# A change to a kernel

A Trainium2 kernel in Tile. Each change is traced through the code before it is run; then its result is given, and at the end why.

## The inputs

From the reference program:

~~~python
D_MODEL = 1024
BATCH = 1
SEQ = 1024
DEPTH = 2
GRID_W = 64
CTX_LEN = 256
N_MIXERS = 2
EPS = 1e-6
S5_GC = 16
S5_G = D_MODEL // S5_GC
S5_P = 64
MLA_H = 16
MLA_NOPE = 64
MLA_ROPE = 32
MLA_V = 64
MLA_QL = D_MODEL // 2
MLA_KVL = D_MODEL // 4
MLA_QK = MLA_NOPE + MLA_ROPE
ROPE_BASE = 10000.0
Q_BLOCK = 128
FFN_HIDDEN = ((8 * D_MODEL + 3 * 256 - 1) // (3 * 256)) * 256
kernel_name = 'hybrid_s5_mla_adaln_prefix_trunk'
_drawn_inputs = setup_inputs
def setup_inputs(seed: int = 0) -> dict:
    key = jax.random.key(seed)
    ks = iter(jax.random.split(key, 64))
    f32 = jnp.float32
    D = D_MODEL
    NA = (DEPTH + 1) // 2
    NB = DEPTH // 2
    def nrm(shape, scale):
        return jax.random.normal(next(ks), shape, f32) * scale
    n = jnp.arange(S5_P, dtype=f32)
    return {
        'x': nrm((BATCH, SEQ, D), 1.0),
        'c': nrm((BATCH, D), 1.0),
        'ctx': nrm((BATCH, CTX_LEN, D), 1.0),
        'c_ctx': nrm((D,), 1.0),
        'mod_w': nrm((DEPTH, D, 6 * D), 0.5 * D ** -0.5),
        'mod_b': nrm((DEPTH, 6 * D), 0.02),
        'norm_mix': 1.0 + nrm((DEPTH, D), 0.02),
        'norm_ffn': 1.0 + nrm((DEPTH, D), 0.02),
        'ffn_w_in': nrm((DEPTH, D, 2 * FFN_HIDDEN), D ** -0.5),
        'ffn_w_out': nrm((DEPTH, FFN_HIDDEN, D), FFN_HIDDEN ** -0.5),
        's5_w_in': nrm((NA, D, D), D ** -0.5),
        's5_A_re': -0.5 + nrm((NA, 2, S5_G, S5_P), 0.01),
        's5_A_im': math.pi * n + nrm((NA, 2, S5_G, S5_P), 0.01),
        's5_log_step': jax.random.uniform(next(ks), (NA, 2, S5_G), f32, math.log(1e-3), math.log(1e-1)),
        's5_B_re': nrm((NA, 2, S5_G, S5_P, S5_GC), (2 * S5_GC) ** -0.5),
        's5_B_im': nrm((NA, 2, S5_G, S5_P, S5_GC), (2 * S5_GC) ** -0.5),
        's5_C_re': nrm((NA, 2, S5_G, S5_GC, S5_P), S5_P ** -0.5),
        's5_C_im': nrm((NA, 2, S5_G, S5_GC, S5_P), S5_P ** -0.5),
        's5_D': nrm((NA, D), 1.0),
        's5_w_glu': nrm((NA, D, 2 * D), D ** -0.5),
        's5_w_out': nrm((NA, D, D), D ** -0.5),
        'mla_w_in': nrm((NB, D, MLA_QL + MLA_KVL + MLA_ROPE), D ** -0.5),
        'mla_q_a_norm': 1.0 + nrm((NB, MLA_QL), 0.02),
        'mla_kv_a_norm': 1.0 + nrm((NB, MLA_KVL), 0.02),
        'mla_w_q_b': nrm((NB, MLA_QL, MLA_H * MLA_QK), MLA_QL ** -0.5),
        'mla_w_kv_b': nrm((NB, MLA_KVL, MLA_H * (MLA_NOPE + MLA_V)), MLA_KVL ** -0.5),
        'mla_q_norm': 1.0 + nrm((NB, MLA_QK), 0.02),
        'mla_k_norm': 1.0 + nrm((NB, MLA_QK), 0.02),
        'mla_w_o': nrm((NB, MLA_H * MLA_V, D), (MLA_H * MLA_V) ** -0.5),
    }
def setup_inputs(seed=0):
    import zlib
    import numpy as np
    out = dict(_drawn_inputs(seed))
    spreads = {}
    factors = {'ctx': 7.948,
     'c_ctx': 3.31,
     'norm_mix': 8.0,
     'norm_ffn': 6.52,
     's5_A_re': 8.0,
     's5_A_im': 3.028,
     's5_log_step': 3.649,
     's5_B_re': 4.44,
     's5_B_im': 4.391,
     's5_C_re': 4.298,
     's5_C_im': 4.118,
     'mla_q_a_norm': 8.0,
     'mla_kv_a_norm': 8.0,
     'mla_w_q_b': 2.831,
     'mla_q_norm': 8.0,
     'mla_k_norm': 8.0}
    for name, (base, spread) in spreads.items():
        noise = np.random.default_rng([zlib.crc32(name.encode()), seed]).standard_normal(out[name].shape)
        drawn = base * np.exp(spread * noise) if base else spread * noise
        out[name] = __import__('jax').numpy.asarray(drawn.astype(out[name].dtype))
    for name, factor in factors.items():
        out[name] = (out[name] * factor).astype(out[name].dtype)
    return out
~~~

## The kernel

This version passes the check below. Parts that the changes do not touch are left out, as marked.

~~~python
import math
import numpy as np
import concourse.bass as bass
import concourse.tile as tile
from concourse import mybir
F32 = mybir.dt.float32
F32R = mybir.dt.float32r
I32 = mybir.dt.int32
AF = mybir.ActivationFunctionType
ALU = mybir.AluOpType
AX = mybir.AxisListType
PSUM = bass.MemoryType.PSUM
DRAM = bass.MemoryType.DRAM
D = 1024
SEQ = 1024
CTX = 256
TB = 8
JC = CTX // TB
JL = SEQ // TB
J = JC + JL
# ... lines 21 to 25 left out
C16 = 16
# ... lines 27 to 58 left out
def _constants():
# ... lines 60 to 86 left out
    sg = np.ones((128, 3), np.float32)
# ... lines 88 to 92 left out
def _prepare(inp):
# ... lines 94 to 99 left out
    cc = np.stack([a["c"][0], a["c_ctx"]])
    o["cc"] = cc
    o["cT"] = cc.reshape(2, 8, 128).transpose(2, 1, 0).reshape(128, 16)
    mw = a["mod_w"]
# ... lines 104 to 122 left out
    cr, ci = (a[n][0].transpose(3, 1, 0, 2) for n in ("s5_C_re", "s5_C_im"))
# ... lines 124 to 151 left out
def trunk(tc, I, out, dbg=None):
# ... lines 153 to 166 left out
    V, S, Q, T, D_ = (Engine(*e) for e in zip("VSQTD", (nc.vector, nc.scalar, nc.gpsimd, nc.tensor, nc.sync)))
    dma = D_.dma_start
    def mul(o, a, b, e=V):
        e.tensor_tensor(o, a, b, op=ALU.mult)
    def add(o, a, b, e=V):
# ... lines 172 to 174 left out
    def ts(o, a, s1, s2, o0, o1, e=V):
        e.tensor_scalar(o, a, s1, s2, op0=o0, op1=o1)
    def copy(o, a):
        S.activation(o, a, AF.Copy)
    def gather(o, a):
        Q.dma_start(o, a, accum_op=ALU.add)
    def split(h, l, x):
        S.activation(h, x, AF.Copy)
        V.tensor_tensor(l, x, h.bitcast(F32), op=ALU.subtract)
# ... lines 184 to 188 left out
    def pool(name, bufs=1, side="left", space=None):
        kw = {} if space is None else {"space": space}
        cm = tc.tile_pool(name=name, bufs=bufs, side=side, reuse_waits="tile", **kw)
        p = cm.__enter__()
        opened.append((p, cm))
        return p
    def close(*ps):
        for p in ps:
            i = [k for k, (q, _) in enumerate(opened) if q is p][0]
            opened.pop(i)[1].__exit__(None, None, None)
# ... lines 199 to 207 left out
    def psA(n=2):
        return pp.tile([128, 2, 512], F32, name="psA", tag="psA", bufs=n)
    def psG():
        return psA(4)
    nB = [3]
    def psB(n=None):
        return pp.tile([128, 512], F32, name="psB", tag="psB", bufs=n or nB[0])
# ... lines 215 to 219 left out
    class Weights:
        def __init__(self, specs, ahead=4, raws=3, scratch=None, raw=None):
            self.specs, self.ahead, self.raws, self.scratch, self.raw = specs, ahead, raws, scratch, raw or wraw
# ... lines 223 to 226 left out
        def load(self):
            while len(self.loaded) < len(self.specs):
                aps, n = self.specs[len(self.loaded)]
                if self.held + len(aps) > self.raws:
# ... lines 231 to 233 left out
                for ap in aps:
                    ts_.append(self.raw(len(self.loaded)))
                    dma(ts_[-1][:, :n * 128], ap)
                self.loaded.append(ts_)
        def emit(self):
# ... lines 239 to 248 left out
            w = x.shape[-1]
            split(o[:, 0, :w], o[:, 1, :w], x)
# ... lines 251 to 254 left out
            self.ready.append(o)
        def quarters(self, s, w):
            return [t[:, k * w:k * w + w] for t in self.loaded[s] for k in range(2)]
        def combined(self, s, j, w):
            a11, a12, a21, a22 = self.quarters(s, w)
            if j == 0:
                self.s1, self.s2 = (self.scratch()[:, :w] for _ in range(2))
# ... lines 262 to 271 left out
        def take(self):
            while len(self.ready) < 1 + self.ahead and self.pos < len(self.items):
                self.emit()
            return self.ready.pop(0)
        def whole(self, n):
            return [self.take() for _ in range(-(-n // 4))]
    def weights(specs):
        ws, ns = Weights([((ap,), n) for ap, n in specs]), iter(specs)
        return lambda: ws.whole(next(ns)[1])
    def mm3(outs, w, xs, nk, ks=None):
        for k in range(nk) if ks is None else ks:
            wk = slice(k % 4 * 128, k % 4 * 128 + 128)
            for i, (wpart, part) in enumerate(((1, 0), (0, 1), (0, 0))):
                for n, o in enumerate(outs):
                    T.matmul(o, w[k // 4][:, wpart, wk], xs(k, n)[part],
                             start=(k == 0 and i == 0), stop=(k == nk - 1 and i == 2))
    deferred = []
    def const(name, w, p=cp):
        t = p.tile([128, w], F32, name=name)
        if p is cp:
            deferred.append((t, I[name]))
        else:
            dma(t, I[name])
        return t
    def load_consts():
        for t, ap in deferred:
            dma(t, ap)
        deferred.clear()
# ... lines 300 to 317 left out
    def mod_gain(l, half):
        i = (1 if half == 0 else 4) * 8
        n = 2 * l + half
        V.scalar_tensor_tensor(amul[:, n], modv[l][:, i:i + 8, :], 1.0,
                               gn[:, n * 8:n * 8 + 8, None].to_broadcast([128, 8, 2]),
                               op0=ALU.add, op1=ALU.mult)
    def mshift(l, half, ft, v):
        return modv[l][:, (0 if half == 0 else 24) + ft, v:v + 1]
    def mgate(l, half, ft, v):
        return modv[l][:, (16 if half == 0 else 40) + ft, v:v + 1]
    def single(pst):
        while True:
            t = pst()
            for n in range(t.shape[1]):
                yield t[:, n]
    def square(o, x):
        S.activation(o, x, AF.Square)
    def rstd_of(acc, dim, ncol, nsub, pst, r=None):
        w = ncol // nsub
        for n, o in zip(range(nsub), single(pst)):
            a = acc[:, n * w:n * w + w]
            T.matmul(o[:, :w], ones, a, start=True, stop=True)
            S.activation(a, o[:, :w], AF.Sqrt, bias=eps, scale=1.0 / dim)
        r = acc if r is None else r
        V.reciprocal(r, acc)
        return r
    def halves(t):
        return t.rearrange("p (n w) -> p n w", n=2)
    def psN():
        return psB(8).rearrange("p (n w) -> p n w", n=1)
    behind_of = []
    def modnorm(p, xs, ncol, nsub, ranges, l, half, put, pst, nb=3, spare=None, order=range(8)):
        acc = spare[0] if spare else p.tile([128, ncol], F32, name="acc", tag="nacc", bufs=1)
        if behind_of:
            V.tensor_copy(acc[:, 0:1], behind_of.pop())
        for f in range(8):
            if f == 0:
                square(acc, xs[0])
            else:
                sq = spare[f] if spare else p.tile([128, ncol], F32, name="sq", tag="ns", bufs=nb)
                square(sq, xs[f])
                add(acc, acc, sq, Q)
            if f % 2:
                yield
        r = rstd_of(acc, D, ncol, nsub, pst, spare and spare[1])
        yield
        for ft in order:
            t = xs[ft] if spare else p.tile([128, ncol], F32, name="nt", tag="ns", bufs=nb)
            mul(t, xs[ft], r, (V, Q)[ft // 4])
            for view, v in ranges:
                S.activation(view(t), view(t), AF.Identity, bias=mshift(l, half, ft, v),
                             scale=amul[:, 2 * l + half, ft, v:v + 1])
            put(ft, t)
            yield
    def put_split(h, new):
        def put(ft, t):
            h.append(new())
            split(h[-1][:, 0], h[-1][:, 1], t)
        return put
    def put_seven(p, h, new, w):
        first = {}
        def put(ft, t):
            if ft < 4:
                first[ft] = t
                return
            a = first.pop(ft - 4)
# ... lines 384 to 390 left out
            for k, b in ((0, halves(a)), (2, halves(t)), (4, c)):
                n = b.shape[1]
                split(o[:, k:k + n, 0], o[:, k:k + n, 1], b)
            h.append(o)
        return put
    SEVEN = (0, 2, 4, 6, 5, 1, 3)
    def step(g, n=1):
        for _ in range(n):
            if g is not None:
                next(g, None)
    def mixed(t):
        return t.rearrange("p (t j) -> p t j", j=J)
    R0 = ((lambda t: mixed(t)[:, :, 0:JC], 1), (lambda t: mixed(t)[:, :, JC:J], 0))
    RL = ((lambda t: t, 0),)
    def hl_of(tiles, w):
        return lambda k, n: (tiles[k][:, 0, n * w:n * w + w], tiles[k][:, 1, n * w:n * w + w])
    ubd = [dp.tile([TB, C16, 8, J], F32, name=f"ub{f}") for f in range(8)]
    ybd = [dp.tile([128, TOK], F32, name=f"yb{f}") for f in range(8)]
    ktd = [dp.tile([4, 32, 240], F32, name=f"kd{f}") for f in range(16)]
    xld = dp.tile([128, 8, SEQ], F32, name="xld")
    qd = dp.tile([HEADS, 2, 128, 512], F32, name="qd")
    kd = dp.tile([HEADS, 128, TOK], F32, name="kdr")
    vd = dp.tile([HEADS, 128, 10, 64], F32, name="vd")
    rkd = dp.tile([8, 2, TOK], F32, name="rkd")
# ... lines 415 to 421 stand in the diff
    f8 = sp.tile([128, GD], F32, name="f8")
    bp = [sp.tile([128, TB, GD], F32, name=n) for n in ("bpr", "bpi")]
    cpw = [sp.tile([128, TB, GD], F32, name=n) for n in ("cpr", "cpi")]
    bb1 = sp.tile([128, GD + 1, C16], F32, name="bb1")
    bb2 = sp.tile([128, GD, C16], F32, name="bb2")
    sg = const("sg", 3)
    def frac(o, y, n):
        ts(n, y, MAGIC, MAGIC, ALU.add, ALU.subtract)
        sub(o, y, n)
    def trig(c, s, f, a, scale=TWO_PI_DOWN):
        S.activation(a, f, AF.Abs)
        S.activation(s, f, AF.Sin, scale=scale)
        S.activation(c, a, AF.Sin, scale=-TWO_PI_DOWN, bias=hpi)
    def mod_first(st):
        cT = st.tile([128, 8, 2], F32, name="cT")
        dma(cT.rearrange("p a b -> p (a b)"), I["cT"])
# ... lines 438 to 457 stand in the diff
        add(modv[0][:, 0:16, :].rearrange("p (n q) v -> p q n v", q=4),
            pt.rearrange("p (q n r) -> p q n r", q=4, n=4)[:, :, :, 0:2],
            modb[:, 0:16, None].rearrange("p (n q) v -> p q n v", q=4).to_broadcast([128, 4, 4, 2]))
        mod_gain(0, 0)
    def discretise(st):
        W = GD
        def small(name, dt=F32):
            return st.tile([128, W], dt, name=name)
        are, aim, ls = small("are"), small("aim"), small("ls")
        for t, n in ((are, "are"), (aim, "aim"), (ls, "ls")):
            dma(t, I[n])
        t1, t2, t3 = small("t1"), small("t2"), small("t3")
        dt_ = small("dt")
        ni = small("ni", I32)
        def tanh_exp(o, x):
            S.activation(t1, x, AF.Tanh, scale=0.5)
            ts(t2, t1, -1.0, 1.0, ALU.mult, ALU.add)
            V.reciprocal(t2, t2)
            ts(t1, t1, 1.0, 1.0, ALU.mult, ALU.add)
            mul(o, t1, t2)
        ts(t3, ls, LOG2E, MAGIC, ALU.mult, ALU.add)
        ts(t3, t3, MAGIC, -126.0, ALU.subtract, ALU.max)
        ts(t3, t3, 127.0, 0.0, ALU.min, ALU.add)
        V.scalar_tensor_tensor(dt_, t3, -LN2_HI, ls, op0=ALU.mult, op1=ALU.add)
        V.scalar_tensor_tensor(dt_, t3, -LN2_LO, dt_, op0=ALU.mult, op1=ALU.add)
        tanh_exp(dt_, dt_)
        ts(t3, t3, 127.0, 8388608.0, ALU.add, ALU.mult)
        V.tensor_copy(ni, t3)
        mul(dt_, dt_, ni.bitcast(F32))
        la = small("la")
        S.activation(la, are, AF.Abs)
        mag = small("mag")
        V.scalar_tensor_tensor(t3, la, -1.0, dt_, op0=ALU.mult, op1=ALU.mult)
        tanh_exp(mag, t3)
        ph = small("ph")
        mul(ph, aim, dt_)
        ts(ph, ph, INV_2PI, 0.0, ALU.mult, ALU.add)
        frac(ph, ph, t1)
        cs, sn = small("cs"), small("sn")
        trig(cs, sn, ph, t1)
        pr = st.tile([128, 9, W], F32, name="pr")
        pi = st.tile([128, 9, W], F32, name="pi")
# ... lines 500 to 506 left out
        ts(t2, ph, 8.0, 0.0, ALU.mult, ALU.add)
        frac(f8, t2, t1)
        c8, s8 = small("c8"), small("s8")
        trig(c8, s8, f8, t1)
        m1 = st.tile([128, 8, W], F32, name="m1")
        m3_ = st.tile([128, 8, W], F32, name="m3")
        for a in (1, 2, 4):
            ar_ = pr[:, a:a + 1].to_broadcast([128, a, W])
            ai_ = pi[:, a:a + 1].to_broadcast([128, a, W])
# ... lines 516 to 524 left out
            return t.rearrange("p t (r d) -> p t r d", d=2)[:, :, :, d]
        c8b = c8[:, None, :].to_broadcast([128, 8, W])
        s8b = s8[:, None, :].to_broadcast([128, 8, W])
        for o, (x1, x2), op in ((bp[0], (pr, pi), ALU.add), (bp[1], (pi, pr), ALU.subtract)):
            mul(m1, x1[:, 0:8], c8b)
            mul(m3_, x2[:, 0:8], s8b)
            V.tensor_tensor(by_d(o, 0), by_d(m1, 0)[:, ::-1], by_d(m3_, 0)[:, ::-1], op=op)
            V.tensor_tensor(by_d(o, 1), by_d(m1, 1), by_d(m3_, 1), op=op)
# ... lines 533 to 539 stand in the diff
        V.reciprocal(den, den)
        ts(t1, pr[:, 1], 1.0, 0.0, ALU.subtract, ALU.add)
        mul(t2, t1, la)
        mul(cr, pi[:, 1], li)
        sub(cr, cr, t2)
        mul(cr, cr, den)
        mul(t2, pi[:, 1], la)
        mul(ci, t1, li)
# ... lines 548 to 559 stand in the diff
            cib = ci[:, g0:g0 + gh, None].to_broadcast([128, gh, C16])
            o1, o2 = bb1[:, g0:g0 + gh], bb2[:, g0:g0 + gh]
            mul(o1, b1, crb)
            mul(tb, b2, cib)
            add(o1, o1, tb)
# ... lines 565 to 586 stand in the diff
    def w_in_mod(xc, f, e):
        t = xc[:, f]
        for view, v in R0:
            a, b = amul[:, 0, f, v:v + 1], mshift(0, 0, f, v)
            if e is S:
# ... lines 592 to 654 stand in the diff
            gather(o, a)
        owed.clear()
    def stack(k, name, p_, x1, x2, e, p, nb):
        k0 = 4 * k
        def pw(t):
            return t.rearrange("p t g -> p g t")[:, k0:k0 + 4, :, None].to_broadcast(sh)
        def cf(t):
            return t[:, :, None, :].to_broadcast(sh)
        u = ge.tile(sh, F32, name="su", tag="su" + name, bufs=1 if e is Q else 2)
        a = p.tile(sh, F32, name=name, tag=name, bufs=nb)
        mul(a, pw(p_[0]), cf(x1), e)
        mul(u, pw(p_[1]), cf(x2), e)
        if e is Q:
            add(a, a, u, e)
        else:
            owed.append((a.rearrange("p g t c -> p (g t c)"), u.rearrange("p g t c -> p (g t c)")))
        return a.rearrange("p g t c -> p g (t c)")
    def stack_in(k):
        k0 = 4 * k
# ... lines 674 to 683 stand in the diff
    def turned(k):
        bs, (cs, c1) = sbs.pop(k), scs[k]
        q, half = k // 2, k % 2
        if half == 0:
            pks[q] = psB()
        pk = pks[q]
# ... lines 690 to 696 stand in the diff
        for gi in range(2):
            s = 2 * half + gi
            o = pk[32 * s:32 * s + 32]
            def b2(d):
                kk = 4 * k + 2 * gi + d
                return bb1[:, kk:kk + 2, :].rearrange("p a b -> p (a b)")
            for d, oc, c0 in ((0, 128, 0), (1, 0, 16)):
                T.matmul(o[:, oc:oc + 112], b2(d), cs[:, 2 * gi + d, c0:c0 + 112], start=True, stop=True,
                         tile_position=(0, 32 * s))
            for d in range(2):
                T.matmul(o[:, 112:128], b2(d), c1[:, 2 * gi + d, :], start=d == 0, stop=d == 1,
                         tile_position=(0, 32 * s))
        bts[k] = bt
    def lag_out(q):
        kt = gp.tile([128, 240], F32, name="kt", bufs=1)
        pk = pks.pop(q)
        copy(kt[:, :112], pk[:, :112])
        copy(kt[:, 128:240], pk[:, 128:240])
        V.scalar_tensor_tensor(kt[:, 112:128], dmask, dk[:, q:q + 1], pk[:, 112:128], op0=ALU.mult, op1=ALU.add)
        dma(ktd[q].rearrange("s c k -> (s c) k"), kt)
    def lag_in(q):
        mt = gp.tile([128, 4, 128], F32, name="mt", bufs=3)
        for t in range(TB):
            dma(mt[16 * t:16 * t + 16],
                ktd[q][:, 0:16, 16 * (7 - t):16 * (7 - t) + 128].rearrange("g c k -> c g k"))
        mts[q] = mt
    def load_u(ft):
        ug = gp.tile([128, 8, JX], F32, name="ug")
        dma(ug[:, :, :J], ubd[ft].rearrange("t c g j -> (t c) g j"))
        return ug
# ... lines 727 to 733 stand in the diff
        return t.rearrange("p g (d j) -> p g d j", d=2)[:, :, :, :J]
    def turns_in(t):
        return pairs(t)
    def turns_out(t):
        return pairs(t[:, :, :2 * JX])
    def tables_a(n):
        def flat(t):
            return t[:, :2 * sht[2]].rearrange("p (a b) -> p a b", a=2)[:, :, :2 * JX]
        ty = flat(wp.tile([128, 1024], F32, name="ty", tag="wr"))
        tn = flat(wp.tile([128, 1024], F32, name="tn", tag="wb", bufs=6))
        for i in range(4):
            l = slice((i % 2) * JX, (i % 2) * JX + JX)
            S.activation(ty[:, i // 2, l], idx[:, l], AF.Copy, scale=f8[:, 4 * n + i:4 * n + i + 1])
        S.activation(tn, ty, AF.Identity, bias=magic)
        tys[n] = ty, tn
    def tables_b(n):
        ty, tn = tys[n]
        V.scalar_tensor_tensor(ty, tn, MAGIC, ty, op0=ALU.subtract, op1=ALU.subtract)
    def tables_c(n):
        ty, tn = tys.pop(n)
        tcs = gp.tile(sht, F32, name="tcs", bufs=4)
# ... lines 755 to 795 stand in the diff
        for sw in range(2):
            v = psA()
            for i in range(4):
                d = i % 2
                T.matmul(v[:, i // 2, d * J:d * J + J], bt[:, i, 64 * sw:64 * sw + 128],
                         ug[:, (2 * n + i // 2) % 8, d:d + J], start=True, stop=True)
            va.append(v)
        return va
    def in_turn(n, va):
        pq = []
        for v, t, nm in zip(va, tab[n], ("ww", "pq")):
            p_ = gt.tile(sh4, F32, name=nm, tag=nm, bufs=NW if nm == "ww" else NPC)
            mul(p_.rearrange("p (g d) j -> p g d j", g=2),
                v[:, :, :2 * J].rearrange("p g (d j) -> p g d j", d=2), turns_in(t))
            pq.append(p_)
        owed.append(tuple(p_.rearrange("p a j -> p (a j)") for p_ in pq))
        return pq[0]
    def states(w):
        z = wp.tile([128, 1024], F32, name="zz", tag="wb", bufs=6)[:, :4 * J].rearrange("p (a b) -> p a b", a=4)
# ... lines 815 to 817 left out
    def scans(n, w, z):
        def scan(o, x_, i, init):
            m_ = o.shape[-1]
            V.tensor_tensor_scan(o, r8[:, 4 * n + i:4 * n + i + 1].to_broadcast([128, m_]), x_,
                                 init, op0=ALU.mult, op1=ALU.add)
        for i in (1, 3):
            scan(z[:, i, 0:JC - 1][:, ::-1], w[:, i, 0:JC - 1][:, ::-1], i, 0.0)
        for i in (0, 2):
            scan(z[:, i, 1:J], w[:, i, 0:J - 1], i, 0.0)
        for i in (1, 3):
            scan(z[:, i, JC:J][:, ::-1], w[:, i, JC:J][:, ::-1], i, z[:, i, 0:1])
    def turn_back(n, z):
        qc = gt.tile(sh4, F32, name="qc", bufs=2)
        qs = gt.tile(sh4, F32, name="qs", bufs=2)
# ... lines 832 to 834 left out
    def out_products(n, rot):
        cs, cw = scs.pop(n)[0], cws.pop(n)
        ug, mt = ugs[n // 4], mts[n // 2]
        py = psB()
        for gi in range(2):
            o = py[:, gi * J:gi * J + J]
            T.matmul(o, mt[:, (2 * n + gi) % 4], ug[:, (2 * n + gi) % 8, :J], start=True, stop=False)
            for d in range(2):
                for i in range(2):
                    T.matmul(o, (cs, cw)[i][:, 2 * gi + d], rot[i][:, 2 * gi + d],
                             start=False, stop=d == 1 and i == 1)
        return py
    def out_copy(n, py):
        f = n // 4
        if n % 4 == 0:
            gys[f] = gt.tile([128, 8, J], F32, name="gy", bufs=NGY)
        gl = (2 * n) % 8
        copy(gys[f][:, gl:gl + 2], py[:, :2 * J].rearrange("p (g j) -> p g j", g=2))
    def store_y(f_):
        dst = ybd[f_].rearrange("(g c) (t j) -> t c g j", g=8, t=TB)
        for t in range(TB):
            dma(dst[t], gys[f_][16 * t:16 * t + 16])
# ... lines 857 to 859 left out
    for n in range(2):
        pend[n] = states(in_turn(n, in_products(n)))
        settle()
    rot = None
    pinned.update("VSQTD")
    for n in range(NS5 + 1):
        if n % 4 == 0 and n + 4 < NS5:
            ugs[n // 4 + 1] = load_u(n // 4 + 1)
        if n % 2 == 0 and (n + AHEAD + 2) // 2 < NS5 // 2:
            load_c((n + AHEAD + 2) // 2)
        if n + 2 < NS5:
# ... lines 871 to 888 stand in the diff
        if n % 2 == 1 and (n + AHEAD + 1) // 2 < NS5 // 2:
            sign_c((n + AHEAD + 1) // 2)
        if n + 3 < NS5:
            tables_b(n + 3)
        if n + 2 < NS5:
            pend[n + 2] = states(in_turn(n + 2, va))
        if n + 4 < NS5:
            stack_in(n + 4)
        settle()
        if n + 3 < NS5 and n % 2 == 0:
            lag_out((n + 2) // 2)
        if n + 3 < NS5:
# ... lines 901 to 908 stand in the diff
            ws.load()
        if n == 31:
            ws.ahead = 0
            ws.ahead = 0
            first_w = [ws.whole(8)]
    close(gp, ge, sp)
    xp = pool("x0", 1, "right")
    x = xp.tile([128, 8, TOK], F32, name="x")
    hA = pool("hA", 8, "right")
    def tA():
# ... lines 919 to 931 stand in the diff
    s1 = pool("s1")
    s0 = pool("s0")
    sbc.append(s0.tile([128, 1024], F32, name="sbc1"))
    def mod_row(l, i, vecs=(1, 0)):
        w = wraw()
        dma(w, I["mt0"][i - 16] if l == 0 else I["mt1"][i])
        for v in vecs:
            scr = s0.tile([128, 1024], F32, name="scr", tag="scr", bufs=1) if v else w
            V.scalar_tensor_tensor(scr, w, 1.0, sbc[v], op0=ALU.mult, op1=ALU.mult,
                                   accum_out=modv[l][:, i, v:v + 1])
    todo = [(0, i) for i in range(16, 48)] + [(1, i) for i in range(16)]
    def mod_rows(n):
        for _ in range(n):
            mod_row(*todo.pop(0))
# ... lines 946 to 953 left out
    def resid0(m, pv, c0, half):
        for n in range(2):
            for v, js in ((1, slice(0, JC)), (0, slice(JC, J))):
                xv = mixed(x[:, m, c0 + n * 320:c0 + n * 320 + 320])[:, :, js]
                V.scalar_tensor_tensor(xv, mixed(pv[n])[:, :, js], mgate(0, half, m, v), xv,
                                       op0=ALU.mult, op1=ALU.add)
    def gelu_y(o, raw):
        y = s0.tile([128, 640], F32, name="gy", tag="gy", bufs=2)
        S.activation(y, raw, AF.Gelu_apprx_tanh)
        split(o[:, 0], o[:, 1], y)
        return o
    def load_gy(out_):
        for ft in range(8):
            o = tA()
            raw = o[:, 1].bitcast(F32)
            dma(raw, ybd[ft][:, 640:1280])
            out_.append(gelu_y(o, raw))
            yield
    h = []
    gyt = [gelu_y(tA(), x[:, ft, 0:640]) for ft in range(8)]
    pinned.clear()
    close(pp)
# ... lines 976 to 978 left out
    for c in range(2):
        av = []
        for m in range(8):
            pts = [psG(), psG()]
            first = c == 0 and m == 0
            wts = first_w if first else [ws.whole(8), ws.whole(8)]
            for ks in [[k] for k in range(8)] if first else [range(8)]:
                for pt, wt in zip(pts, wts):
                    mm3([pt[:, 0, :320], pt[:, 1, :320]], wt, hl_of(gyt, 320), 8, ks)
            pts = [pt[:, :, :320] for pt in pts]
            sg = s0.tile([128, 2, 320], F32, name="sg", tag="sg", bufs=2)
            S.activation(sg, pts[0], AF.Sigmoid)
            mul(sg, pts[1], sg)
            o = tB()
            split(halves(o[:, 0]), halves(o[:, 1]), sg)
            av.append(o)
            if c == 0 and m == 0:
                for v in range(2):
                    dma(sbc[v], bass.AP(tensor=I["cc"].tensor, offset=I["cc"].offset + v * 1024, ap=[[0, 128], [1, 1024]]))
                    S.activation(sbc[v], sbc[v], AF.Silu)
            if c == 1 and m in (1, 2, 3, 4, 7):
                step(bgn)
            mod_rows((0, 3, 3, 3, 3, 3, 3, 3, 3, 3, 3, 3, 3, 3, 1, 0)[8 * c + m])
            if c == 0:
                V.tensor_copy(x[:, m, 0:1], sg[:, 0, 0:1])
                dma(x[:, m], I["xT"][:, m])
# ... lines 1005 to 1008 left out
        else:
# ... lines 1010 to 1013 left out
            close(s0, hA)
            hS = pool("hS0", 4, "right")
            bg, rate = bgn, 1
        for m in range(8):
            wt = ws.whole(8)
            pt = psG()
            mm3([pt[:, 0, :320], pt[:, 1, :320]], wt, hl_of(av, 320), 8)
            step(bg, rate)
# ... lines 1022 to 1029 left out
    def ffn_weights(l, p, raws=3, raw=None, chunks=2):
        specs = []
        def hid(i):
            specs.append(([I[f"fi{l}"][m] for m in (i, NH + i)], 8))
        def proj(i0, n):
            specs.extend(((I[f"fo{l}"][m][:, i0 * 128:(i0 + n) * 128],), n) for m in range(8))
        for _ in range(chunks):
# ... lines 1037 to 1046 left out
        return Weights(specs, 4, raws, lambda: p.tile([128, 512], F32, name="ws", tag="ws", bufs=3), raw)
    def pair_of(p, ws, h, w, pst):
        banks = single(pst)
        def product(j):
            wt = ws.take()
            o = next(banks)[:, :w]
            for k in range(4):
                b = h[k][:, SEVEN[j]]
                for i, (wpart, part) in enumerate(((1, 0), (0, 1), (0, 0))):
                    T.matmul(o, wt[:, wpart, k * 128:k * 128 + 128], b[:, part],
# ... lines 1057 to 1060 left out
        sg = p.tile([128, 2, w], F32, name="sg", tag="sg", bufs=2)
        copy(u, product(0))
        add(sg[:, 0], u, product(1))
# ... lines 1064 to 1067 left out
        add(sg[:, 1], u, o5)
        add(up[:, 1], up[:, 0], o5)
        add(up[:, 0], up[:, 0], o3)
        add(sg[:, 1], sg[:, 1], product(6))
        S.activation(sg, sg, AF.Silu)
        mul(sg, sg, up)
        return sg
    def ffn(p, new, ws, l, h, nsub, w, resid_to, pst, extra=lambda i: None, bg=None):
        def hidden(i):
            sg = pair_of(p, ws, h, w * nsub // 2, pst)
            n_ = sg.shape[1]
            o = new()
            split(o[:, 0].rearrange("p (n w) -> p n w", n=n_),
                  o[:, 1].rearrange("p (n w) -> p n w", n=n_), sg)
            extra(i)
            return o
        def project(i0, tiles):
            n_ = len(tiles)
            last = i0 + n_ == NH
            for m in range(8):
                pts = [o[:, :w] for _, o in zip(range(nsub), single(pst))]
                mm3(pts, ws.whole(n_), hl_of(tiles, w), n_)
                if last:
                    step(bg)
                resid_to(m, pts, last)
# ... lines 1093 to 1095 left out
        for gsz in GROUPS[l]:
# ... lines 1097 to 1099 left out
            for i in range(1, gsz):
                tiles.append(hidden(i0 + i))
                if i0 + i >= NH - EARLY:
                    k = next(early, None)
                    if k == 0 and bg is not None:
                        behind_of.append(tiles[-1][:, 0, 0:1].bitcast(F32))
                    if k is not None:
                        step(bg)
# ... lines 1108 to 1110 left out
        step(bg, 13)
    h1, h2, h3 = [], [], []
    def extra0(i):
        mod_row(1, 16 + i, (0,))
    def extra1(i):
        if i < 10:
            mod_row(1, 38 + i, (0,))
        if i == 10:
            add(modv[1][:, 16:48, 0], modv[1][:, 16:48, 0], modb[:, 64:96])
            V.scalar_tensor_tensor(amul[:, 3, :, 0], modv[1][:, 32:40, 0], 1.0, gn[:, 24:32],
                                   op0=ALU.add, op1=ALU.mult)
    def resid_ffn0(c):
        def f(m, pv, last):
            resid0(m, pv, c * 640, 1)
            if last and c == 1:
                dma(xld[:, m].rearrange("p (t j) -> p t j", t=TB), mixed(x[:, m])[:, :, JC:J])
        return f
    close(s1, hB)
# ... lines 1129 to 1131 left out
    def tA2():
        if not hA:
            close(hS)
            hA.append(pool("hA2", 8, "right"))
# ... lines 1136 to 1146 left out
    sc = pool("sc")
# ... lines 1148 to 1157 left out
    def low_tiles(c):
        ckn.append(qa[c].tile([128, 2, 2, 640], F32R, name="ckn"))
        qan.append([qa[c].tile([128, 2, 512], F32R, name=f"qan{k}") for k in range(4)])
# ... lines 1161 to 1163 left out
    NS = 2
# ... lines 1165 to 1176 left out
    def part(c, h, bg, late):
        tk = m1.tile([128, 640], F32, name="tk", bufs=1)
        dma(tk, I["tk"][:, c * 640:c * 640 + 640])
        acc, raws = None, []
        for m in (4, 5, 6, 0, 1, 2, 3):
# ... lines 1182 to 1194 left out
            if m == 6:
                sq = m1.tile([128, 640], F32, name="sq", tag="ns", bufs=NS)
# ... lines 1197 to 1209 left out
            else:
# ... lines 1211 to 1215 left out
                if m in (4, 0):
                    acc = qa[0].tile([128, 640], F32, name="acc", tag="lacc", bufs=1)[:, :ncol]
                    square(acc, raw)
                else:
                    sq = m1.tile([128, 640], F32, name="sq", tag="ns", bufs=NS)[:, :ncol]
                    square(sq, raw)
                    add(acc, acc, sq, Q)
            if m == 6:
                raws = []
# ... lines 1225 to 1259 left out
    def squares(pt, w, e):
        sq = mp.tile([128, 640], F32, name="sq", bufs=2)[:, :w]
# ... lines 1262 to 1266 left out
    def queries_out(hd, wt, first, last):
        pt = psA(3)
# ... lines 1269 to 1273 left out
        def small():
            if first:
                qacc[:] = [pp.tile([128, 512], F32, name="qacc", tag="qacc", bufs=1)]
            for n in range(2):
                for i in range(2):
                    T.matmul(qacc[0][0:32], selr[:, 31 - hd - 16 * n:63 - hd - 16 * n], sqs[n][:, i],
                             start=first and n == 0 and i == 0, stop=last and n == 1 and i == 1)
        later(small)
    def keys_in(hp_, wt):
# ... lines 1283 to 1291 left out
        def small():
            pk = psB(1)
            kraw[hp_].append(pk)
            for k in range(4):
                for i in range(2):
                    T.matmul(pk[:, :320], selr[:, 128 - 32 * k:256 - 32 * k],
                             sqs[k // 2][:, i, k % 2 * 320:k % 2 * 320 + 320],
                             start=(k, i) == (0, 0), stop=(k, i) == (3, 1))
        later(small)
    def values_out(hg, wt):
        vt = big().rearrange("p (h a d) -> p h a d", h=4, a=10)
        for i in range(0, 10, 4):
            pt = psA(3)
            ns = range(min(4, 10 - i))
# ... lines 1306 to 1330 left out
    def keys_spread(hp_):
# ... lines 1332 to 1334 left out
        bt = big()
# ... lines 1336 to 1338 left out
    def keys_out(hp_):
        raw, bt = kraw.pop(hp_)
# ... lines 1341 to 1351 left out
        pt = psB(1)
# ... lines 1353 to 1366 left out
    next_w = weights([(I[wsrc[a][0]][i], wsrc[a][1]) for a, i in seq])
# ... lines 1368 to 1409 left out
    def split_v(hd):
        _, vt, vr = kv[hd]
# ... lines 1412 to 1422 left out
    def scores_a(n, b):
        hd, hf = units[n]
        kt, qt = kv[hd][0], qts[n]
        pa = pp.tile([128, 2, 512], F32, name="psS", tag="psS", bufs=2)
# ... lines 1427 to 1434 left out
    def scores_b():
# ... lines 1436 to 1439 left out
        pb = pp.tile([128, 256], F32, name="psE", tag="psE", bufs=1)
# ... lines 1441 to 1445 left out
        sc = scq[:, i, hd:hd + 1]
# ... lines 1447 to 1471 left out
        pt = pp.tile([128, 512], F32, name="psT", tag="psT", bufs=2)
# ... lines 1473 to 1484 left out
        for part in range(2):
# ... lines 1486 to 1570 left out
    next_w = weights([(I["wo"][m], 8) for m in range(8)] * 2)
# ... lines 1572 to 1576 left out
    h, h1, ot1 = [], [], []
# ... lines 1578 to 1597 left out
def kernel(**inputs):
# ... lines 1599 to 1603 left out
    I = {n[3:]: nc.dram_tensor(n, v.shape, mybir.dt.from_np(v.dtype), kind="ExternalInput").ap()
# ... lines 1605 to 1612 left out
~~~

## The check

Each version is built for the chip and then run in the instruction-level simulator with its race detector on. The run must end, and the outputs must be finite and agree with the reference within bounds. A version can fail by a data race, a semaphore race, a deadlock, NaN or inf, wrong values, a read of memory that it has not written, or a refusal by the build. The simulator fills memory that was never written with NaN and refuses most reads of bytes that still belong to an earlier tile. Tile gives a tile its slot at its first write; tiles of one tag take their slots in the order in which the code first writes them, while other ready work may be reordered; a deadlock over slots is found when the kernel is built.

## Change 1, to the kernel above

~~~diff
--- before.py
+++ after.py
@@ -415,7 +415,7 @@
     rsd = dp.tile([HEADS, SEQ], F32, name="rsd")
     od = dp.tile([HEADS, 2, 128, 512], F32, name="od")
     pp = pool("ps0", 4, space=PSUM)
-    sl = pool("s5l")
+    hq = pool("s5q", 8)
     sp = pool("s5p", 1, "right")
     GD = 2 * G
     r8 = pp.tile([128, GD], F32, name="r8", tag="r8", bufs=1)
@@ -438,20 +438,17 @@
         S.activation(cT, cT, AF.Silu)
         m2 = st.tile([128, 512], F32, name="m2")
         Q.memset(m2, 0.0)
-        pa = [psA() for _ in range(2)]
-        pts = [pa[n // 2][:, n % 2] for n in range(4)]
+        pts = psB()
         for k in range(8):
             mw = st.tile([128, 2048], F32, name="mw", bufs=4)
             dma(mw, I["mw0"][k])
             for n in range(4):
-                T.matmul(pts[n][32 * n:32 * n + 2, :], cT[:, k, :], mw[:, n * 512:n * 512 + 512],
+                T.matmul(pts[32 * n:32 * n + 2, :], cT[:, k, :], mw[:, n * 512:n * 512 + 512],
                          start=k == 0, stop=k == 7, tile_position=(0, 32 * n))
-            if k == 0:
-                step(g, 2)
             if k == 3:
                 load_consts()
         for n in range(4):
-            copy(m2[32 * n:32 * n + 2], pts[n][32 * n:32 * n + 2, :])
+            copy(m2[32 * n:32 * n + 2], pts[32 * n:32 * n + 2, :])
         pt = psB()
         for i in range(4):
             T.transpose(pt[:, i * 128:i * 128 + 128], m2[:, i * 128:i * 128 + 128], ident)
@@ -533,7 +530,8 @@
         for o, x, k in zip(cpw, (pr, pi), (1.0, -1.0)):
             S.activation(by_d(o, 0), by_d(x, 0)[:, 1:9], AF.Copy, scale=k)
             ts(by_d(o, 1), by_d(x, 1)[:, 8:0:-1], k, 0.0, ALU.mult, ALU.add)
-        den, cr, ci, li = small("den"), small("cr"), small("ci"), aim
+        den, li = small("den"), aim
+        cr, ci = (sp.tile([128, W], F32, name=n) for n in ("cr", "ci"))
         mul(den, la, la)
         mul(t1, li, li)
         add(den, den, t1)
@@ -548,12 +546,15 @@
         V.scalar_tensor_tensor(ci, t2, -1.0, ci, op0=ALU.mult, op1=ALU.subtract)
         mul(ci, ci, den)
         ts(ci, ci, sg[:, 0:1], 0.0, ALU.mult, ALU.add)
+        ts(bp[1], bp[1], sg[:, 0:1], 0.0, ALU.mult, ALU.add)
+        return cr, ci
+    def coefficients(cr, ci):
         Q.memset(bb1[:, GD], 0.0)
         gh = GD // 4
+        def part():
+            return hq.tile([128, 640], F32, name="hq", tag="hq")[:, :gh * C16].rearrange("p (a b) -> p a b", b=C16)
         for g0 in range(0, GD, gh):
-            b1 = st.tile([128, gh, C16], F32, name="b1")
-            b2 = st.tile([128, gh, C16], F32, name="b2")
-            tb = st.tile([128, gh, C16], F32, name="tb")
+            b1, b2, tb = part(), part(), part()
             dma(b1.rearrange("p a b -> p (a b)"), I["b1"][:, g0 * C16:(g0 + gh) * C16])
             dma(b2.rearrange("p a b -> p (a b)"), I["b2"][:, g0 * C16:(g0 + gh) * C16])
             crb = cr[:, g0:g0 + gh, None].to_broadcast([128, gh, C16])
@@ -565,22 +566,23 @@
             mul(o2, b2, crb)
             mul(tb, b1, cib)
             sub(o2, o2, tb)
-        ts(bp[1], bp[1], sg[:, 0:1], 0.0, ALU.mult, ALU.add)
-    hp = pool("s5h", 8)
-    def load_x(p, c):
-        x = p.tile([128, 8, 640], F32, name="xc", bufs=1)
+            yield
+    N0, N1 = 6 * J, 2 * J
+    def load_x(p, c0, w, tag):
+        x = p.tile([128, 8, w], F32, name=tag, tag=tag, bufs=1)
         for f in range(0, 8, 2):
-            dma(x[:, f:f + 2], I["xT"][:, f:f + 2, c * 640:c * 640 + 640])
+            dma(x[:, f:f + 2], I["xT"][:, f:f + 2, c0:c0 + w])
         return x
     def w_in_norm(p, xc):
-        acc = p.tile([128, 640], F32, name="acc", tag="nacc", bufs=1)
+        w = xc.shape[-1]
+        acc = p.tile([128, 640], F32, name="acc", tag="nacc", bufs=1)[:, :w]
         square(acc, xc[:, 0])
         for f in range(1, 8):
-            sq = p.tile([128, 640], F32, name="sq", tag="ns", bufs=3)
+            sq = p.tile([128, 640], F32, name="sq", tag="ns", bufs=2)[:, :w]
             square(sq, xc[:, f])
             add(acc, acc, sq, (V, Q)[f % 2])
         yield
-        r = rstd_of(acc, D, 640, 2, psA)
+        r = rstd_of(acc, D, w, w // 320, psA)
         for f in range(8):
             mul(xc[:, f], xc[:, f], r, (V, Q)[f % 2])
         yield
@@ -592,63 +594,57 @@
                 S.activation(view(t), view(t), AF.Identity, bias=b, scale=a)
             else:
                 ts(view(t), view(t), a, b, ALU.mult, ALU.add)
-    def w_in_split(xc, f):
-        o = hp.tile([128, 2, 640], F32R, name="h")
-        split(o[:, 0], o[:, 1], xc[:, f])
-        return o
-    def w_in_mm(c, h, beside):
-        for m in range(8):
-            w = next_w()
-            pt = psA()
-            mm3([pt[:, 0, :320], pt[:, 1, :320]], w, hl_of(h, 320), 8)
-            ut = hp.tile([128, 640], F32, name="ut", bufs=2)
-            copy(ut.rearrange("p (n w) -> p n w", n=2), pt[:, :, :320])
-            for t in range(4):
-                dma(ubd[m][4 * c + t].rearrange("c g j -> g c j"), ut[:, t * J:t * J + J])
-            beside(m)
-    next_w = weights([(I["swi"][m], 8) for m in range(8)] * 2)
-    st = pool("st")
-    x = load_x(st, 0)
+    wsi = Weights([((I["swi"][m],), 8) for m in range(8)] * 2)
+    def w_in_out(m, ut, t0):
+        for t in range(ut.shape[-1] // J):
+            dma(ubd[m][t0 + t].rearrange("c g j -> g c j"), ut[:, t * J:t * J + J])
+    def w_in_first(m):
+        pt, pb = psA(), psB()
+        mm3([pt[:, 0, :320], pt[:, 1, :320], pb[:, :320]], wsi.whole(8), hl_of(h0, 320), 8)
+        ut = hp.tile([128, N0], F32, name="ut", bufs=1)
+        copy(halves(ut[:, :640]), pt[:, :, :320])
+        copy(ut[:, 640:], pb[:, :320])
+        w_in_out(m, ut, 0)
+    def w_in_last(m, w):
+        pb = psB()
+        mm3([pb[:, :320]], w, hl_of(h1, 320), 8)
+        ut = hq.tile([128, N1], F32, name="u1", bufs=1)
+        copy(ut, pb[:, :320])
+        w_in_out(m, ut, 6)
+    st = pool("st", 1, "right")
+    sd = pool("sd")
+    sa = pool("sa")
+    x = load_x(st, 0, 640, "xc")
     dma(*deferred.pop(0))
-    sa = pool("sa")
-    g = w_in_norm(st, x)
+    factors = discretise(sd)
+    for _ in w_in_norm(st, x):
+        pass
     mod_first(sa)
-    close(sa)
-    h = []
-    for f in range(8):
-        w_in_mod(x, f, (V, V, S)[f % 3])
-        h.append(w_in_split(x, f))
-    close(st)
-    st = pool("st")
-    x = load_x(st, 1)
-    g = w_in_norm(st, x)
-    def beside(m):
-        step(g if m in (0, 3) else None)
-        if m == 4:
-            for f in range(8):
-                w_in_mod(x, f, S)
-    w_in_mm(0, h, beside)
-    h = [w_in_split(x, f) for f in range(8)]
-    sa = pool("sa")
-    discretise(sa)
-    close(sa)
-    close(st)
+    xb = load_x(st, 640, 320, "xb")
+    for _ in w_in_norm(st, xb):
+        pass
+    close(sa, sd)
+    hp = pool("s5h", 8)
+    h0 = [hp.tile([128, 2, N0], F32R, name="h") for _ in range(8)]
+    for xc, c0 in ((x, 0), (xb, 640)):
+        for f in range(8):
+            w_in_mod(xc, f, (V, V, S)[f % 3])
+            o = h0[f][:, :, c0:c0 + xc.shape[-1]]
+            split(o[:, 0], o[:, 1], xc[:, f])
     JX = J + 1
     idx = const("idx", 2 * JX, sp)
     dmask = const("dmask", C16, sp)
     dk = const("dk", 16, sp)
-    ge = pool("ge", 1, "right")
-    gp = pool("gs", 2, "right")
     coef, sbs, scs, cws, bts, pks, mts = {}, {}, {}, {}, {}, {}, {}
     def load_c(q):
-        c = ge.tile([128, 2, 8, C16], F32, name="cc", bufs=6)
+        c = ge.tile([128, 2, 8, C16], F32, name="cc", bufs=4)
         dma(c.rearrange("p a b c -> p a (b c)"), I["c12"][q])
         coef[q] = c
     def sign_c(q):
         c = coef[q]
         S.activation(c[:, 0], c[:, 0], AF.Copy, scale=sg[:, 1:2])
     sh = [128, 4, TB, C16]
-    AHEAD = 6
+    AHEAD = 4
     owed = []
     def settle():
         for o, a in owed:
@@ -674,10 +670,10 @@
         sbs[k] = stack(k, "sb", bp, bb1[:, k0:k0 + 4], bb2[:, k0:k0 + 4], Q, ge, 2)
     def stack_out(k):
         c = coef[k // 2][:, :, 4 * (k % 2):4 * (k % 2) + 4]
-        scs[k] = stack(k, "sc", cpw, c[:, 0], c[:, 1], V, gp, 8), c[:, 0]
+        scs[k] = stack(k, "sc", cpw, c[:, 0], c[:, 1], V, ge, 6), c[:, 0]
     def swap(k):
         cs = scs[k][0]
-        cw = gp.tile([128, 4, 128], F32, name="cw", bufs=4)
+        cw = gp.tile([128, 4, 128], F32, name="cw", bufs=3)
         dma(cw[0:64], cs[64:128])
         dma(cw[64:128], cs[0:64])
         cws[k] = cw
@@ -690,7 +686,7 @@
         pt = psB()
         for s in range(4):
             T.transpose(pt[:, s * 128:s * 128 + 128], bs[:, s], ident)
-        bt = gp.tile([128, 4, 192], F32, name="bt", bufs=3)
+        bt = gp.tile([128, 4, 192], F32, name="bt", bufs=2)
         ptv = pt.rearrange("p (a b) -> p a b", a=4)
         copy(bt[:, :, 0:128], ptv)
         copy(bt[:, :, 128:192], ptv[:, :, 0:64])
@@ -727,7 +723,7 @@
     def pad_u(ft):
         copy(ugs[ft][:, :, J:JX], ugs[ft][:, :, 0:1])
     ugs, gys, tab, tys = {}, {}, {}, {}
-    NPC, NW, NGY = 2, 3, 2
+    NPC, NW, NGY = 2, 3, 1
     sh4 = [128, 4, J]
     sht = [128, 2, 2 * JX + 2]
     def pairs(t):
@@ -755,41 +751,57 @@
         tsn = gp.tile(sht, F32, name="tsn", bufs=4)
         trig(tcs[:, :, :2 * JX], tsn[:, :, :2 * JX], ty, tn, sg[:, 2:3])
         tab[n] = tcs, tsn
-    def beside(m):
-        if m == 1:
+    g = coefficients(*factors)
+    for m in range(8):
+        w_in_first(m)
+        if m < 4:
+            step(g)
+        if m == 0:
+            x = load_x(st, N0, N1, "xc1")
+            g1 = w_in_norm(st, x)
+        if m in (1, 2):
+            step(g1)
+        if m == 3:
+            h1 = []
+            for f in range(8):
+                w_in_mod(x, f, S)
+                h1.append(hq.tile([128, 2, N1], F32R, name="hq", tag="hq"))
+                split(h1[f][:, 0], h1[f][:, 1], x[:, f])
+            close(st)
+            ge = pool("ge", 1, "right")
             for q in range(AHEAD // 2 + 1):
                 load_c(q)
                 sign_c(q)
-        if m == 4:
-            for k in range(2):
-                stack_in(k)
-                stack_out(k)
-                settle()
-                turned(k)
+        if m >= 5:
+            stack_in(m - 5)
+            stack_out(m - 5)
+            settle()
+    close(hp)
+    gp = pool("gs", 2, "right")
+    gt = pool("gr", 2)
+    wsi.ahead, wsi.raws = 2, 2
+    w_in_last(0, wsi.whole(8))
+    ugs[0] = load_u(0)
+    for k in range(3):
+        turned(k)
+        if k == 0:
+            stack_out(3)
+            settle()
+        if k < 2:
+            swap(k)
+        if k == 1:
             lag_out(0)
             lag_in(0)
-            swap(0)
-        if m == 6:
-            for k in range(2, 4):
-                stack_in(k)
-                stack_out(k)
-                settle()
-            turned(2)
-            for k in range(1, 2):
-                swap(k)
+    for n in range(3):
+        tables_a(n)
+        tables_b(n)
+        tables_c(n)
+    stack_in(3)
+    settle()
+    for m in range(1, 4):
         if m == 3:
-            ugs[0] = load_u(0)
-        if 5 <= m:
-            tables_a(m - 5)
-            tables_b(m - 5)
-            tables_c(m - 5)
-        if m == 7:
-            for k in range(4, AHEAD):
-                stack_out(k)
-                settle()
-    w_in_mm(1, h, beside)
-    close(hp)
-    gt = pool("gr", 2)
+            wsi.ahead = 0
+        w_in_last(m, wsi.whole(8))
     def in_products(n):
         bt, ug = bts.pop(n), ugs[n // 4]
         va = []
@@ -871,18 +883,24 @@
             swap(n + 2)
         if n % 2 == 1 and (n + 1) // 2 < NS5 // 2:
             lag_in((n + 1) // 2)
+        if n < 4:
+            w = wsi.whole(8)
         if n < NS5:
             scans(n, *pend[n])
         if n + 3 < NS5:
             tables_a(n + 3)
         if n > 0:
             out_copy(n - 1, out_products(n - 1, rot))
+            if n % 4 == 0:
+                store_y(n // 4 - 1)
         if n + 2 < NS5:
             va = in_products(n + 2)
         if n < NS5:
             rot = turn_back(n, pend.pop(n)[1])
         if n + 3 < NS5:
             turned(n + 3)
+        if n < 4:
+            w_in_last(n + 4, w)
         if n + AHEAD < NS5:
             stack_out(n + AHEAD)
         settle()
@@ -901,8 +919,6 @@
             tables_c(n + 3)
         if n % 4 == 1 and n + 3 < NS5:
             pad_u(n // 4 + 1)
-        if n % 4 == 1 and n > 1:
-            store_y(n // 4 - 1)
         if n == 28:
             ws = Weights([((I[a][i],), 8) for _ in range(2) for a, i in
                           [("swg", i) for m in range(8) for i in (8 + m, m)] + [("swo", m) for m in range(8)]], 4, 2)
@@ -919,13 +935,11 @@
         return hA.tile([128, 2, 640], F32R, name="ha", tag="ha")
     def raw_y(ft):
         dma(x[:, ft, 0:640], ybd[ft][:, 0:640])
-    for ft in range(7):
+    for ft in range(8):
         raw_y(ft)
-    store_y(7)
-    raw_y(7)
     first_w.append(ws.whole(8))
     ws.ahead = 4
-    close(gt, sl)
+    close(gt, hq)
     sb = pool("sb")
     sbc = [sb.tile([128, 1024], F32, name="sbc")]
     hB = pool("hB", 8)
~~~

### Trace

1. Hunks in order.
 - `sl = pool("s5l")` becomes `hq = pool("s5q", 8)`.
 - `mod_first` takes one `psB` bank in place of two `psA` tiles and drops `step(g, 2)`.
 - `discretise` puts `cr`, `ci` in `sp`, scales `bp[1]` by `sg[:, 0:1]` itself and returns `cr, ci`. The `bb1`/`bb2` loop becomes the generator `coefficients` on tag `hq`.
 - `load_x` and `w_in_norm` take a width; tag `ns` goes from 3 to 2 buffers.
 - w_in is cut into 6 J and 2 J columns (`w_in_first`, `w_in_last`), with weights from `wsi`.
 - The prologue now runs `discretise(sd)`, the norm, then `mod_first(sa)`.
 - Buffers: `cc` 6 to 4, `sc` moved to `ge` with 6, `cw` 3, `bt` 2, `NGY` 1, `AHEAD` 4.
 - The main loop takes `wsi` weights for n < 4, and `store_y` moves to n % 4 == 0. The tail reads all eight `raw_y` in one loop.

2. `mod_first` bank. Matmuls write `pts[32 * n:32 * n + 2, :]` with `tile_position=(0, 32 * n)`, n = 0..3, each `start=k == 0`. Could one group's start clear another's bits? The Trainium skill's PSUM page says the zero region is the bank times the written 32-partition quadrants. M = 2 from partition 32n touches one quadrant only. K is 128 for all, so there is a single row tile. The four groups stay independent, and 512 fp32 fills exactly one bank.

3. PSUM count: `psA` 2 x 2 banks, `psB` 3, `r8` 1, total 8. `w_in_first` takes one `psA` and one `psB`: 320 + 320 + 320 = 960 = 6 x 160 columns. `w_in_last` takes 320 = 2 x 160. Times 0..5 and 6..7 of `ubd` are all written.

4. `hq` sizes: `gh` = 128 / 4 = 32, and 32 x 16 = 512 of 640 elements. The h1 tile is 2 x 320 = 640 elements, the same bytes. `coefficients` yields four times and is stepped for m = 0..3, so `bb1` is complete before `stack_in(0)` at m = 5. Its column GD is zeroed by the memset before the loop.

5. Weight count: `wsi` has 16 specs. First pass 8, then m = 0, m = 1..3, and `w_in_last(n + 4, w)` for n = 0..3: 8 + 1 + 3 + 4 = 16. It comes out even.

6. `sb` has two buffers, and `stack_in(0)`, `(1)`, `(2)` come before `turned(0)`. Does the third write wait for ever? It waits on Pool for the release of sb 0, whose readers are the TensorE transposes in `turned(0)`. TensorE work before them is w_in_first(7) and w_in_last(0). Their operands come from `h0`, `h1` and split weights, none of which follows `stack_in(2)` on Pool. The printed lines show no cycle, since other ready work may move ahead.

7. `NGY` = 1: at n = 4, `out_copy(3)` ends f = 0 and `store_y(0)` follows at once. `out_copy(4)` at n = 5 then first writes the next `gy`. At n = 32 `store_y(7)` runs, before `raw_y(7)`. Every store precedes its reader in the code.

8. `sc` with 6 buffers: at trip n, tiles n..n+4 are live after `out_products(n - 1)` has used its own. That is 5, within 6.

9. Constants, now that `discretise` moved. Who writes `sg` before its first read? `sg = const("sg", 3)` takes the default `p=cp`, and `const` then runs only `deferred.append((t, I[name]))`. No DMA is issued there. The writes come from `load_consts()`, or from one `dma(*deferred.pop(0))`.

10. New order of the prologue: `x = load_x(...)`, `dma(*deferred.pop(0))`, `factors = discretise(sd)`, norm, `mod_first(sa)`. `load_consts()` is called only inside `mod_first`, at `if k == 3`. `discretise` reads `sg[:, 0:1]` in `ts(ci, ci, sg[:, 0:1], 0.0, ...)` and in `ts(bp[1], bp[1], sg[:, 0:1], 0.0, ...)`. Both are traced before `mod_first`.

11. Could the popped entry be `sg` itself? The calls that fill the early list are in left-out lines, so this is argued from the printed ones. Between `sg = const("sg", 3)` and the pop, no other `const` call to `cp` is printed; `idx`, `dmask` and `dk` go to `sp` and come later. So `sg` is the last entry. It would be entry 0 only if the list held nothing else, and then `load_consts()` at k = 3 would load nothing. That function loops over the list and is placed just before `ident` and `modb` are used in `mod_first`, which points to other entries ahead of `sg`.

12. Does a dependency repair the order? Tile derives dependencies from the traced order. The `ts` reads come first and the DMA into `sg` later, so the tracker sees a write after a read and would hold the DMA behind the reads. Nothing makes the reads wait for data. In the version before, `discretise(sa)` ran after `mod_first`, hence after `load_consts()`. The moved call took that ordering away.

13. The same question for `hpi` in `trig`: its origin is in left-out lines, so nothing is concluded. Pool sides: `st` is on the right above `sp`, `sd` and `sa` on the left above `hq`; `close(sa, sd)`, then `hp`, then `close(st)` before `ge` on the right. The nesting holds.

14. Weighing: PSUM sharing, the `wsi` counts, `gy` and `sc` close. The `sb` slots show no cycle. The fault left is `sg`, read by `discretise` before any DMA fills it, on every schedule, unless `sg` were the only deferred constant. The forecast is a read of never-written memory, met in the factor computation.

Verdict before the run: it reads memory that it has not written, or goes out of bounds (chance of passing: 10 in 100).

### Result

The version read memory that it had not written, or went out of bounds.

~~~text
RuntimeError: Attempt to read data for sbuf tensor sg_134 (id: 25) accessed memory that's uninitialized
~~~

## Trying a fix

Steps 9 to 12 already found this fault. The message's `sg_134` (id 25) is the three-column constant `sg`, which `discretise(sd)` now reads before `load_consts()` fills it. A repair can flush the deferred constants before that call; this also covers any others that it reads.

~~~diff
--- before.py
+++ after.py
@@ -617,4 +617,5 @@
     x = load_x(st, 0, 640, "xc")
     dma(*deferred.pop(0))
+    load_consts()
     factors = discretise(sd)
     for _ in w_in_norm(st, x):
~~~

Every tile still in `deferred` gets its DMA before the first read in `discretise`, so the scales by `sg[:, 0:1]` depend on written data. The later call at `k == 3` finds an empty list and issues nothing. No tile, slot or byte is added. The failing version got through the build, which speaks against a slot deadlock or lack of space. A race or a wrong value further on could have been hidden by this early stop. Chance of passing: 77 in 100.

The patched version passed the check.

The pass confirms that flushing `deferred` before `discretise(sd)` gives `sg` its data; the patched version was not run on a chip. The patch cures the fault and takes back no other part of the change. It gives up only the late placing of the remaining constant loads, which are now issued ahead of those of `are`, `aim` and `ls`. The call at `if k == 3` stays behind with an empty list.

## Why change 1 failed

The rule is that a write must be traced before the first read, since dependencies follow the traced order; it comes from the code and the message. Before the change, `discretise(sa)` stood after `mod_first`, and so after the flush inside it. A chip would be harmed too: nothing has loaded the tile yet, so `ci` and `bp[1]` are scaled by whatever its SBUF bytes hold.

The trace in hindsight. Steps 9 to 12 decided it, and the message confirms the tile they named. Step 8 holds on a recount: `stack_out(n + AHEAD)` with `AHEAD` = 4 is emitted after `out_products(n - 1)`, which leaves tiles n..n+4 live, five within six buffers. Step 11 rested on left-out calls that fill `deferred`; the result settles that the popped entry was not `sg`. Step 13 left `hpi` open; the message names `sg` alone, so no fault of `hpi` is shown. Step 6 left the `sb` slots on reordering; the patched version keeps those lines and passed, so no build deadlock arises there.

To carry over. When a setup routine moves earlier in a kernel whose constants are loaded by a deferred list, find the call that flushes the list and check that it is traced before each constant's first read.
